# A change to a kernel

A Trainium2 kernel in Tile for eight cores. Each change is traced through the code before it is run; then its result is given, and at the end why.

## The inputs

From the reference program:

~~~python
D_MODEL = 1024
BATCH = 1
SEQ = 256
DEPTH = 2
HEAD_DIM = 64
BLK = 128
H_SB = 4
DIL_PATTERNS = ((128, 1), (512, 4), (2048, 16))
H_PER_DIL = 2
H_DIL = H_PER_DIL * len(DIL_PATTERNS)
H_SWA_Q = 6
H_SWA_KV = 2
SWA_WINDOW = 128
N_BUCKETS = 32
MAX_REL_DIST = 2048
N_SOFT_HEADS = H_DIL + H_SWA_Q
D_FF = 2816
RMS_EPS = 1e-6
ADA_CHUNKS = 9
IN_SPLITS = (H_SB * HEAD_DIM, H_SB * HEAD_DIM, H_SB * HEAD_DIM,
             H_DIL * HEAD_DIM, H_DIL * HEAD_DIM, H_DIL * HEAD_DIM,
             H_SWA_Q * HEAD_DIM, H_SWA_KV * HEAD_DIM, H_SWA_KV * HEAD_DIM,
             D_MODEL, D_MODEL, D_MODEL)
D_IN = sum(IN_SPLITS)
kernel_name = 'hybrid_sb_dilated_swa_macaron'
_drawn_inputs = setup_float32
def setup_float32(seed: int = 0) -> dict:
    key = jax.random.key(0)
    ks = jax.random.split(key, 18)
    f32 = jnp.float32
    nrm = lambda k, shape, scale: jax.random.normal(k, shape, f32) * scale
    return {
        'x': nrm(ks[0], (BATCH, SEQ, D_MODEL), 1.0),
        'c': nrm(ks[1], (BATCH, D_MODEL), 1.0),
        'w_ada': nrm(ks[2], (DEPTH, D_MODEL, ADA_CHUNKS * D_MODEL), 0.5 * D_MODEL ** -0.5),
        'b_ada': nrm(ks[3], (DEPTH, ADA_CHUNKS * D_MODEL), 0.02),
        'norm_gain': 1.0 + nrm(ks[4], (DEPTH, 3, D_MODEL), 0.05),
        'w_ffn_gate': nrm(ks[5], (DEPTH, 2, D_MODEL, D_FF), D_MODEL ** -0.5),
        'w_ffn_up': nrm(ks[6], (DEPTH, 2, D_MODEL, D_FF), D_MODEL ** -0.5),
        'w_ffn_down': nrm(ks[7], (DEPTH, 2, D_FF, D_MODEL), D_FF ** -0.5),
        'w_in': nrm(ks[8], (DEPTH, D_MODEL, D_IN), D_MODEL ** -0.5),
        'w_br_sb': nrm(ks[9], (DEPTH, H_SB * HEAD_DIM, D_MODEL), (H_SB * HEAD_DIM) ** -0.5),
        'w_br_dil': nrm(ks[10], (DEPTH, H_PER_DIL * HEAD_DIM, D_MODEL), (H_PER_DIL * HEAD_DIM) ** -0.5),
        'w_br_swa': nrm(ks[11], (DEPTH, H_SWA_Q * HEAD_DIM, D_MODEL), (H_SWA_Q * HEAD_DIM) ** -0.5),
        'w_out': nrm(ks[12], (DEPTH, D_MODEL, D_MODEL), D_MODEL ** -0.5),
        'sinks': nrm(ks[13], (DEPTH, H_SWA_Q), 0.5),
        'rel_bias': nrm(ks[14], (N_BUCKETS, N_SOFT_HEADS), 0.5),
        'final_gain': 1.0 + nrm(ks[15], (D_MODEL,), 0.05),
    }
def setup_float32(seed=0):
    import zlib
    import numpy as np
    out = dict(_drawn_inputs(seed))
    spreads = {}
    factors = {'norm_gain': 2.844, 'sinks': 8.0}
    for name, (base, spread) in spreads.items():
        noise = np.random.default_rng([zlib.crc32(name.encode()), seed]).standard_normal(out[name].shape)
        drawn = base * np.exp(spread * noise) if base else spread * noise
        out[name] = __import__('jax').numpy.asarray(drawn.astype(out[name].dtype))
    for name, factor in factors.items():
        out[name] = (out[name] * factor).astype(out[name].dtype)
    return out
def setup_inputs():
    return {k: jnp.asarray(v).astype(jnp.bfloat16) for k, v in setup_float32(0).items()}
~~~

## The kernel

This version passes the check below.

~~~python
import math
import numpy as np
import ml_dtypes
import concourse.bass as bass
from concourse import mybir
BF = mybir.dt.bfloat16
F32 = mybir.dt.float32
I32 = mybir.dt.int32
AF = mybir.ActivationFunctionType
OP = mybir.AluOpType
AX = mybir.AxisListType
G8 = [list(range(8))]
ALLC = ("core_a", "core_b", "hbm")
NEG = -1.0e9
EPS = 1e-6
ET = mybir.EngineType
ENGS = {ET.PE, ET.DVE, ET.Activation, ET.Pool, ET.SP}
FCH = (128, 128, 96)
XL = 1.8
NBANK = 6
DEP = mybir.DependencyInfo(mybir.DependencyClass.Sync, mybir.DependencyReason.DATA)
def input_shard_spec():
    return {
        "c": (None, ALLC),
        "w_ada": (None, ALLC, None),
        "w_ffn_gate": (None, None, None, ALLC),
        "w_ffn_up": (None, None, None, ALLC),
        "w_ffn_down": (None, None, ALLC, None),
    }
def _bucket(n):
    n = np.asarray(n)
    nf = np.maximum(n, 1).astype(np.float32)
    large = 16 + (np.log(nf / np.float32(16)) / np.float32(math.log(2048 / 16)) * np.float32(16)).astype(np.int32)
    return np.where(n < 16, n, np.minimum(large, 31))
def _constants():
    bf = ml_dtypes.bfloat16
    oh = np.zeros((8, 33, 4, 384), np.float32)
    flag = np.zeros((8, 128, 8), np.float32)
    for core in range(8):
        dil = core < 2
        for i in range(384):
            rel = 255 - i
            for u, g in enumerate((0, 2, 1)):
                if dil:
                    w, d = ((128, 1), (512, 4), (2048, 16))[g]
                    ok = rel >= 0 and rel % d == 0 and rel <= w
                else:
                    ok = g == 0 and 0 <= rel <= 127
                oh[core, int(_bucket(rel)) if ok else 32, u, i] = 1.0
            if rel < 1:
                oh[core, 32, 3, i] = 1.0
        flag[core, :, 0] = 0.0 if dil else -1.0e30
        flag[core, :, 1] = 1.0 if dil else 0.0
        flag[core, :, 2] = 0.0 if dil else 1.0
        flag[core, :, 3] = NEG if dil else 0.0
        flag[core, 0:64, 4] = 1.0
        flag[core, 64:128, 4] = -0.5
        flag[core, :, 5] = 0.125
        flag[core, :, 6] = 1.0
        flag[core, 0:64, 7] = 0.125
        flag[core, 64:128, 7] = 1.0
    idn = np.eye(128, dtype=np.float32)
    mats = np.stack([idn, idn[::-1]], axis=1).astype(bf)
    return oh.reshape(8, 33, 1536).astype(bf), flag, mats
def _rev(a):
    step, n = a.ap[-1]
    return bass.AP(tensor=a.tensor, offset=a.offset + (n - 1) * step, ap=[*[list(z) for z in a.ap[:-1]], [-step, n]])
def kernel(tc, ins, outs):
    nc = tc.nc
    oh_n, flag_n, mats_n = _constants()
    oh_d = nc.inline_tensor(oh_n, name="c_onehot")
    flag_d = nc.inline_tensor(flag_n, name="c_flag")
    mats_d = nc.inline_tensor(mats_n, name="c_mats")
    toep = nc.dram_tensor("toep", [1536], BF, kind="Internal")
    pid = nc.partition_id()
    sl = (pid + 6) % 8
    nt = sl // 6
    kv = sl // 3
    is7 = sl // 7
    f0 = pid * 128
    V = nc.vector
    S_ = nc.scalar
    flight, depth = [], [3]
    def load(out, in_):
        i = nc.sync.dma_start(out=out, in_=in_)
        if len(flight) >= depth[0]:
            tc.add_manual_dep(i.ins, flight[-depth[0]].ins.name, DEP, reason="pace")
        flight.append(i)
        return i
    def small(out, in_):
        nc.scalar.dma_start(out=out, in_=in_)
    with tc.sbuf_pool(name="w", bufs=1) as wp, tc.sbuf_pool(name="f", bufs=2) as fp, \
            tc.sbuf_pool(name="ad", bufs=2) as adp, tc.sbuf_pool(name="a", bufs=2) as ap, \
            tc.sbuf_pool(name="h", bufs=4) as hp, tc.psum_pool(name="ps", bufs=6) as pp, \
            tc.psum_pool(name="pb", bufs=1) as pbig, tc.manual_schedule(engines=ENGS):
        def bank(name, dt=F32):
            return pp.tile([128, 512 if dt == F32 else 1024], dt, tag="bank", name=name)
        def big(name):
            return pbig.tile([128, 1024], F32, tag="big", name=name)
        warm = wp.tile([1, 2], F32, name="warm")
        V.memset(warm[:], 0.0)
        S_.activation(warm[:, 1:2], warm[:, 0:1], AF.Tanh)
        cs = wp.tile([128, 1], BF, name="cs")
        load(cs[:], ins["c"].rearrange("o p -> p o"))
        ada = {0: adp.tile([128, 9216], BF, tag="ada", name="ada0")}
        def load_ada(l, a, b):
            for i in range(a, b):
                load(ada[l][:, i * 1024:(i + 1) * 1024], ins["w_ada"][l, :, i * 1024:(i + 1) * 1024])
        load_ada(0, 0, 2)
        mats = wp.tile([128, 2, 128], BF, name="mats")
        small(mats[:], mats_d[:])
        idn, anti = mats[:, 0, :], mats[:, 1, :]
        bad = wp.tile([72, 2, 128], BF, name="bad")
        small(bad[:], ins["b_ada"].rearrange("l (n p) -> n l p", p=128))
        gn = wp.tile([56, 128], BF, name="gn")
        small(gn[0:48, :], ins["norm_gain"].rearrange("l j (n p) -> (l j n) p", p=128))
        small(gn[48:56, :], ins["final_gain"].rearrange("(n p) -> n p", p=128))
        xo = wp.tile([128, 2, 128], BF, name="xo")
        small(xo[:], ins["x"][0].rearrange("(t p) n -> p t n", p=128)[:, :, bass.ds(f0, 128)])
        wg, wu, wd, win, wb, wo = {}, {}, {}, {}, {}, {}
        def load_gu(l, f):
            wg[l, f] = fp.tile([128, 8, 352], BF, tag="wg", name=f"wg{l}{f}")
            wu[l, f] = fp.tile([128, 8, 352], BF, tag="wu", name=f"wu{l}{f}")
            for w_, s_ in ((wg, "w_ffn_gate"), (wu, "w_ffn_up")):
                src = ins[s_][l, f].rearrange("(k p) n -> p k n", p=128)
                for a, b in ((0, 3), (3, 6), (6, 8)):
                    load(w_[l, f][:, a:b], src[:, a:b])
        def load_d(l, f):
            wd[l, f] = fp.tile([128, 3, 1024], BF, tag="wd", name=f"wd{l}{f}")
            for k in range(2):
                load(wd[l, f][:, k, :], ins["w_ffn_down"][l, f, 128 * k:128 * k + 128])
            load(wd[l, f][0:96, 2, :], ins["w_ffn_down"][l, f, 256:352])
        def load_attn(l):
            wi = ins["w_in"][l].rearrange("(k p) n -> p k n", p=128)
            w = win[l] = wp.tile([128, 8, 960], BF, name=f"win{l}")
            offs = [
                (0, sl * 64 + 1920 - nt * 1536), (64, sl * 64 + nt * 512),
                (128, kv * 64 + 2304 - nt * 1280 + is7 * 64), (192, sl * 64 + 256 + nt * 640),
                (256, pid * 64 + 1024), (320, pid * 64 + 1408),
                (384, kv * 64 + 2432 - nt * 1024 + is7 * 64), (448, sl * 64 + 512 + nt * 768), (512, pid * 64 + 1792),
            ]
            for d, o in offs:
                load(w[:, :, d:d + 64], wi[:, :, bass.ds(o, 64)])
            for b in range(3):
                for a in (0, 4):
                    load(w[:, a:a + 4, 576 + 128 * b:704 + 128 * b], wi[:, a:a + 4, bass.ds(f0 + 2560 + 1024 * b, 128)])
        def load_out(l):
            a = wb[l] = wp.tile([128, 8, 128], BF, name=f"wb{l}")
            cols = bass.ds(f0, 128)
            load(a[0:64, 0:2], ins["w_br_dil"][l].rearrange("(h d) n -> d h n", d=64)[:, :, cols])
            load(a[0:64, 2:8], ins["w_br_swa"][l].rearrange("(h d) n -> d h n", d=64)[:, :, cols])
            load(a[64:128, 2:6], ins["w_br_sb"][l].rearrange("(h d) n -> d h n", d=64)[:, :, cols])
            wo[l] = wp.tile([128, 8, 128], BF, name=f"wo{l}")
            for k in (0, 4):
                load(wo[l][:, k:k + 4], ins["w_out"][l].rearrange("(k p) n -> p k n", p=128)[:, k:k + 4, cols])
        load_gu(0, 0)
        load_d(0, 0)
        def attn_consts():
            fr = wp.tile([1, 1536], BF, name="fr")
            for g in range(4):
                pf = bank("pf")
                nc.tensor.matmul(pf[0:1, 0:384], rb[:, g:g + 1], oh[:, g * 384:(g + 1) * 384], start=True, stop=True)
                V.tensor_scalar(out=fr[:, g * 384:(g + 1) * 384], in0=pf[0:1, 0:384], scalar1=8.0, scalar2=None, op0=OP.mult)
            nc.gpsimd.dma_start(out=toep[:].unsqueeze(0), in_=fr[:])
            V.tensor_scalar(out=snf[:], in0=snk[:], scalar1=flag[:, 2:3], scalar2=flag[:, 3:4], op0=OP.mult, op1=OP.add)
            V.tensor_scalar(out=snf8[:], in0=snf[:], scalar1=8.0, scalar2=None, op0=OP.mult)
        ones_c = wp.tile([128, 1], BF, name="ones_c")
        V.memset(ones_c[:], 1.0)
        ones8 = wp.tile([8, 128], F32, name="ones8")
        V.memset(ones8[:], 1.0)
        halft = wp.tile([128, 256], F32, name="halft")
        V.memset(halft[:], 0.5)
        idf = wp.tile([128, 128], F32, name="idf")
        Fs = [wp.tile([128, 130], F32, name="F0"), wp.tile([128, 258], F32, name="F1")]
        for h in range(2):
            V.memset(Fs[h][:, 128 * (h + 1):128 * (h + 1) + 1], 1.0)
        csf = wp.tile([128, 4], F32, name="csf")
        sc = wp.tile([128, 2], BF, name="sc")
        S_.activation(csf[:, 0:1], cs[:], AF.Tanh, scale=0.5)
        V.tensor_scalar(out=csf[:, 1:2], in0=csf[:, 0:1], scalar1=0.5, scalar2=0.5, op0=OP.mult, op1=OP.add)
        V.tensor_tensor(out=csf[:, 2:3], in0=csf[:, 1:2], in1=cs[:], op=OP.mult)
        V.tensor_copy(out=sc[:, 0:1], in_=csf[:, 2:3])
        V.tensor_tensor(out=csf[:, 3:4], in0=csf[:, 2:3], in1=sc[:, 0:1], op=OP.subtract)
        V.tensor_copy(out=sc[:, 1:2], in_=csf[:, 3:4])
        flag = wp.tile([128, 8], F32, name="flag")
        rb = wp.tile([33, 4], BF, name="rb")
        oh = wp.tile([33, 1536], BF, name="oh")
        snk = wp.tile([128, 2], BF, name="snk")
        snf = wp.tile([128, 2], F32, name="snf")
        snf8 = wp.tile([128, 2], F32, name="snf8")
        Bt = wp.tile([128, 4, 256], BF, name="Bt")
        small(flag[:], flag_d[bass.ds(pid, 1)].rearrange("o p f -> (o p) f"))
        small(oh[:], oh_d[bass.ds(pid, 1)].rearrange("o p f -> (o p) f"))
        V.memset(rb[:], 0.0)
        V.memset(rb[32:33, :], NEG)
        for g, ho in enumerate(((sl + 6) % 12, pid + 4, pid + 2)):
            small(rb[0:32, g:g + 1], ins["rel_bias"][:, bass.ds(ho, 1)])
        for l in range(2):
            small(snk[:, l:l + 1], ins["sinks"][l:l + 1, bass.ds(sl % 6, 1)].broadcast_to([128, 1]))
        modf = wp.tile([128, 2, 72], F32, name="modf")
        mown = wp.tile([128, 2, 9], F32, name="mown")
        badT = wp.tile([128, 144], F32, name="badT")
        def mod_send(l, a, b):
            n = b - a
            pm = bank("pm")
            for i, c in enumerate(range(a, b)):
                nc.tensor.matmul(pm[:, 2 * i:2 * i + 2], ada[l][:, c * 128:(c + 1) * 128], sc[:], start=True, stop=True)
            ms = wp.tile([128, n], F32, name=f"ms{l}{a}")
            V.tensor_reduce(ms[:], pm[:, 0:2 * n].rearrange("p (f two) -> p f two", two=2), axis=AX.X, op=OP.add)
            mr = wp.tile([128, 8, n], F32, name=f"mr{l}{a}")
            with tc.collective(replica_groups=G8, shared_outs=[mr[:]], sems=1, stream="M") as cc:
                inc = cc.remote_dma_broadcast_einops(mr[:], ms[:], remote_sem=cc.sems[0], repeat="R p f -> S p R f")
                cc.wait_inc(cc.sems[0], inc, acquire=[mr[:]])
            return mr
        def mod_recv(mr, l, a, b):
            n = b - a
            ma = wp.tile([128, n], F32, name=f"ma{l}{a}")
            V.tensor_reduce(ma[:], mr[:].rearrange("p r f -> p f r"), axis=AX.X, op=OP.add)
            V.tensor_tensor(out=modf[:, l, a:b], in0=ma[:], in1=badT[:, l * 72 + a:l * 72 + b], op=OP.add)
            v = modf[:, l, a:b].rearrange("p (c r) -> p c r", r=8)
            V.tensor_copy(out=mown[:, l, a // 8:b // 8].unsqueeze(2), in_=v[:, :, bass.ds(pid, 1)])
        mr0 = mod_send(0, 0, 16)
        pb = bank("pb", BF)
        for l in range(2):
            nc.tensor.transpose(pb[:, l * 72:(l + 1) * 72], bad[:, l, :], idn[0:72, 0:72])
        nc.tensor.transpose(pb[:, 144:200], gn[:], idn[0:56, 0:56])
        V.tensor_copy(out=badT[:], in_=pb[:, 0:144])
        gown = wp.tile([128, 7], F32, name="gown")
        gall = wp.tile([128, 7, 8], F32, name="gall")
        V.tensor_copy(out=gall[:], in_=pb[:, 144:200].rearrange("p (a r) -> p a r", r=8))
        V.tensor_scalar(out=gown[:].unsqueeze(2), in0=gall[:, :, bass.ds(pid, 1)], scalar1=2.0, scalar2=None, op0=OP.mult)
        V.tensor_copy(out=idf[:], in_=idn)
        px = bank("px", BF)
        xs = []
        for h in range(2):
            nc.tensor.transpose(px[:, h * 128:(h + 1) * 128], xo[:, h, :], idn)
        for h in range(2):
            x0 = hp.tile([128, 128], F32, name="xT")
            V.tensor_copy(out=x0[:], in_=px[:, h * 128:(h + 1) * 128])
            xs.append(x0)
        s1 = wp.tile([128, 6], F32, name="s1")
        m2h = wp.tile([128, 6], F32, name="m2h")
        half = wp.tile([128, 3], F32, name="half")
        V.memset(half[:], 0.25)
        V.memset(half[:, 1:2], 0.5)
        def mod_own(l, a, b):
            mv = mown[:, l].rearrange("p (j t) -> p j t", t=3)
            j0, j1 = (a // 8 + 1) // 3, (b // 8 + 1) // 3
            i = slice(l * 3 + j0, l * 3 + j1)
            if j1 > j0:
                V.scalar_tensor_tensor(out=s1[:, i].unsqueeze(2), in0=mv[:, j0:j1, 1:2], scalar=1.0, in1=gown[:, i].unsqueeze(2), op0=OP.add, op1=OP.mult)
            j0, j1 = a // 24, b // 24
            i = slice(l * 3 + j0, l * 3 + j1)
            if j1 > j0:
                V.tensor_tensor(out=m2h[:, i].unsqueeze(2), in0=mv[:, j0:j1, 2:3], in1=half[:, j0:j1].unsqueeze(2), op=OP.mult)
        mod_recv(mr0, 0, 0, 16)
        mod_own(0, 0, 16)
        def st(ops, after="", out="", lat=0.0, get=0, put=0, big=0):
            return (ops.split(), after.split(), out, lat, get, put, big)
        def gather(x, pay, name, bufs, h):
            sq = hp.tile([128, 128], BF, name="sq")
            S_.activation(sq[:], x[:], AF.Square)
            W = pay.shape[-1]
            H = hp.tile([128, 8, W], BF, name=name, bufs=bufs)
            with tc.collective(replica_groups=G8, shared_outs=[H[:]], sems=1, stream=f"h{h}") as cc:
                inc = cc.remote_dma_broadcast_einops(H[:], pay[:], remote_sem=cc.sems[0], repeat="R p f -> S p R f")
                cc.wait_inc(cc.sems[0], inc, acquire=[H[:]])
            yield st("P.07 A.2", "x", "ss", lat=1.4, get=1, put=1)
            pq = bank("pq")
            nc.tensor.matmul(pq[0:1, 0:128], ones_c[:], sq[:], start=True, stop=True)
            sr = hp.tile([1, 128], F32, name="sr")
            S_.activation(sr[:], pq[0:1, 0:128], AF.Copy, bias=128 * EPS)
            ss = hp.tile([8, 128], F32, name="ss")
            with tc.collective(replica_groups=G8, shared_outs=[ss[:]], sems=1, stream=f"s{h}") as cc:
                inc = cc.remote_dma_broadcast_einops(ss[:], sr[:], remote_sem=cc.sems[0], repeat="R p f -> S (R p) f")
                cc.wait_inc(cc.sems[0], inc, acquire=[ss[:]])
            return H, ss
        def m0_col(l, jj):
            pay = hp.tile([128, 130], BF, name="pay")
            V.tensor_copy(out=pay[:, 128:130], in_=mown[:, l, 3 * jj:3 * jj + 1].broadcast_to([128, 2]))
            return pay
        def gather_h(x, pay, l, jj, h):
            i = l * 3 + jj
            V.tensor_scalar(out=pay[:, 0:128], in0=x[:], scalar1=s1[:, i:i + 1], scalar2=None, op0=OP.mult)
            return (yield from gather(x, pay, "H", 3, h))
        def col_scale(ss):
            yield st("P.1", "ss", "pc", get=1)
            pc = bank("pc")
            nc.tensor.matmul(pc[:, 0:1], ss[:], ones8[:, 0:1], start=True, stop=True)
            yield st("V.95", "pc", "rc", put=1)
            z = pc[:, 0:1]
            y = hp.tile([128, 5], F32, name="rc")
            V.tensor_scalar(out=y[:, 0:1].bitcast(I32), in0=z.bitcast(I32), scalar1=-0.5, scalar2=float(0x5F3759DF), op0=OP.mult, op1=OP.add)
            V.scalar_tensor_tensor(out=y[:, 1:2], in0=z, scalar=y[:, 0:1], in1=y[:, 0:1], op0=OP.mult, op1=OP.mult)
            V.scalar_tensor_tensor(out=y[:, 2:3], in0=y[:, 1:2], scalar=3.0, in1=y[:, 0:1], op0=OP.subtract, op1=OP.mult)
            V.scalar_tensor_tensor(out=y[:, 3:4], in0=z, scalar=y[:, 2:3], in1=y[:, 2:3], op0=OP.mult, op1=OP.mult)
            V.scalar_tensor_tensor(out=y[:, 4:5], in0=y[:, 3:4], scalar=12.0, in1=y[:, 2:3], op0=OP.subtract, op1=OP.mult)
            y = y[:, 4:5]
            return y
        def row_scale(y):
            yield st("P.25 A.16", "rc", "rs", get=1, put=1)
            pr = bank("pr")
            nc.tensor.matmul(pr[:, 0:128], y.broadcast_to([128, 128]), idf[:], start=True, stop=True)
            rs = hp.tile([128, 128], F32, name="rs")
            S_.copy(rs[:], pr[:, 0:128])
            return rs
        def residual(pz, x, i, nxt):
            pay = m0_col(*nxt) if nxt else None
            yield st("V.6 A.2", "pz", "x", put=1)
            xn = hp.tile([128, 128], F32, name="xT")
            V.scalar_tensor_tensor(out=xn[:], in0=pz[:, 0:128], scalar=m2h[:, i:i + 1], in1=x[:], op0=OP.mult, op1=OP.add)
            return xn, pay
        def bc3(rs, n, parts=128):
            return rs[0:parts].unsqueeze(1).broadcast_to([parts, n, 128])
        shared = {}
        def ffn(x, H, ss, l, f, jj, h, nxt):
            i = l * 3 + jj
            act = ap.tile([128, 3, 128], BF, name="act")
            nn = 129 if h == 0 else 128
            pgs, ts = [], {}
            def gates(c):
                n = FCH[c]
                yield st("P1.2", "H", f"g{c}", get=1)
                pg = bank("pg")
                for e, w_ in enumerate((wg[l, f], wu[l, f])):
                    for k in range(8):
                        nc.tensor.matmul(pg[0:n, 256 * e:256 * e + nn], w_[:, k, c * 128:c * 128 + n], H[:, k, 0:nn], start=(k == 0 and e == 0), stop=(k == 7 and e == 1))
                pgs.append(pg)
            def ev1(c):
                yield st("V.46 A.62" if h else "V.6 A.62", f"g{c} rs", f"e{c}", put=1)
                n, pg = FCH[c], pgs[c]
                pv = pg[0:n].rearrange("p (e f) -> p e f", e=2)
                if h == 0:
                    bc = ap.tile([128, 3], F32, name=f"bc{c}")
                    V.tensor_copy(out=bc[0:n, 0:2].unsqueeze(2), in_=pv[:, :, 128:129])
                    V.tensor_scalar(out=bc[0:n, 2:3], in0=pg[0:n, 128:129], scalar1=0.5, scalar2=None, op0=OP.mult)
                    shared[l, f, c] = bc
                bc = shared[l, f, c]
                t12 = ap.tile([128, 2, 128], F32, name="t12", bufs=3)
                V.tensor_tensor(out=t12[0:n], in0=pv[:, :, 0:128], in1=bc3(rs, 2, n), op=OP.mult)
                tb = ap.tile([128, 128], F32, name="t1b", bufs=3)
                S_.activation(tb[0:n], t12[0:n, 0], AF.Identity, bias=bc[0:n, 0:1])
                th = ap.tile([128, 128], F32, name="thf", bufs=3)
                S_.activation(th[0:n], t12[0:n, 0], AF.Tanh, bias=bc[0:n, 2:3], scale=0.5)
                ts[c] = t12, tb, th, bc
            def ev2(c):
                yield st("V.5", f"e{c}", f"a{c}")
                n = FCH[c]
                t12, tb, th, bc = ts[c]
                yy = ap.tile([128, 128], F32, name="yy")
                V.scalar_tensor_tensor(out=yy[0:n], in0=t12[0:n, 1], scalar=bc[0:n, 1:2], in1=tb[0:n], op0=OP.add, op1=OP.mult)
                V.scalar_tensor_tensor(out=act[0:n, c, :], in0=th[0:n], scalar=1.0, in1=yy[0:n], op0=OP.add, op1=OP.mult)
            pd = []
            def down(c):
                yield st("P.6", f"a{c}", f"d{c}", get=2 if c == 0 else 0)
                n = FCH[c]
                if c == 0:
                    pd.extend([bank("pda"), bank("pdb")])
                for m in range(8):
                    nc.tensor.matmul(pd[m // 4][:, m % 4 * 128:(m % 4 + 1) * 128], wd[l, f][0:n, c, m * 128:(m + 1) * 128], act[0:n, c, :], start=(c == 0 and m % 4 == 0), stop=(c == 2 and m % 4 == 3))
            yield from gates(0)
            rc = yield from col_scale(ss)
            rs = yield from row_scale(rc)
            yield from gates(1)
            yield from ev1(0)
            yield from gates(2)
            yield from ev1(1)
            yield from ev2(0)
            yield from down(0)
            yield from ev1(2)
            yield from ev2(1)
            yield from down(1)
            yield from ev2(2)
            yield from down(2)
            yield st("A.6", "d2", "D0", put=1)
            D = ap.tile([128, 8, 128], BF, name="D")
            S_.copy(D[:, 0:4].rearrange("p a b -> p (a b)"), pd[0][:])
            yield st("V.6", "d2", "D", lat=XL, put=1)
            V.tensor_copy(out=D[:, 4:8].rearrange("p a b -> p (a b)"), in_=pd[1][:])
            Rv = ap.tile([128, 8, 128], BF, name="Rv")
            with tc.collective(replica_groups=G8, shared_outs=[Rv[:]], sems=1, stream=f"h{h}") as cc:
                inc = cc.remote_dma_broadcast_einops(Rv[:], D[:], remote_sem=cc.sems[0], rearrange="R p S f -> S p R f")
                cc.wait_inc(cc.sems[0], inc, acquire=[Rv[:]])
            yield st("P.55", "D", "pz", get=1)
            pz = bank("pz")
            for r in range(8):
                nc.tensor.matmul(pz[:, 0:128], idn, Rv[:, r, :], start=(r == 0), stop=(r == 7))
            return (yield from residual(pz, x, i, nxt))
        m0b = wp.tile([128, 2, 8], BF, name="m0b")
        def v_bias(l):
            p = bank("pvb")
            for k in range(8):
                nc.tensor.matmul(p[:, 0:192], m0b[:, l, k:k + 1].broadcast_to([128, 128]), win[l][:, k, 384:576], start=(k == 0), stop=(k == 7))
            bv = wp.tile([128, 192], F32, name=f"bv{l}")
            S_.copy(bv[:], p[:, 0:192])
            return bv
        def attn(x, H, ss, l, h, nxt):
            w = win[l]
            nn = 129 if h == 0 else 128
            nk = h + 1
            wd_ = 128 * nk
            if h == 0:
                shared["K", l], shared["K2", l], shared["V", l] = [], [], []
            Ks, K2s, Vs = shared["K", l], shared["K2", l], shared["V", l]
            yield st("P.6", "H", "q2", get=1)
            pq = bank("pqk")
            pqv = pq[:, 0:387].rearrange("p (b f) -> p b f", f=129)
            def qk_mm(bs):
                for b in bs:
                    for k in range(8):
                        nc.tensor.matmul(pq[:, 129 * b:129 * b + nn], w[:, k, 128 * b:128 * b + 128], H[:, k, 0:nn], start=(k == 0 and b == 2), stop=(k == 7 and b == 1))
            qk_mm((2,))
            yield st("P1.2", "H", "q01")
            qk_mm((0, 1))
            rc = yield from col_scale(ss)
            rs = yield from row_scale(rc)
            yield st("V.5", "rs q01", "k2q")
            if h == 0:
                bq = ap.tile([128, 3], F32, name="bq")
                V.tensor_copy(out=bq[:].unsqueeze(2), in_=pqv[:, :, 128:129])
                shared["bq", l] = bq
            bq = shared["bq", l]
            qk = ap.tile([128, 3, 128], F32, name="qkf")
            qkb = hp.tile([128, 3, 128], BF, name="qkb")
            V.tensor_tensor(out=qk[:, 2], in0=pqv[:, 2, 0:128], in1=rs[:], op=OP.mult)
            V.tensor_scalar(out=qkb[:, 2], in0=qk[:, 2], scalar1=bq[:, 2:3], scalar2=None, op0=OP.add)
            V.tensor_tensor(out=qk[:, 0:2], in0=pqv[:, 0:2, 0:128], in1=bc3(rs, 2), op=OP.mult)
            yield st("A.35", "k2q", "qkA", put=1)
            S_.activation(qkb[:, 0], qk[:, 0], AF.Identity, bias=bq[:, 0:1])
            V.tensor_scalar(out=qkb[:, 1], in0=qk[:, 1], scalar1=bq[:, 1:2], scalar2=None, op0=OP.add)
            if h == 0:
                yield st("P.8 A.2", "H", "bv", get=1, put=1)
                shared["bv", l] = v_bias(l)
            bv = shared["bv", l]
            yield st("P.8", "H", "pv", get=1)
            pv = bank("pv")
            for k in range(8):
                nc.tensor.matmul(pv[:, 0:192], H[:, k, 0:128], w[:, k, 384:576], start=(k == 0), stop=(k == 7))
            yield st("P.06 A.2", "k2q", "k2", get=1, put=1)
            pk = bank("pk")
            nc.tensor.matmul(pk[0:64, 0:128], idn[:, 64:128], qkb[:, 2, :], start=True, stop=True)
            k2 = hp.tile([64, 128], BF, name="k2")
            S_.copy(k2[:], pk[0:64, 0:128])
            Ks.append(qkb)
            K2s.append(k2)
            yield st("P.6", "k2 qkA", "S", big=1)
            Sb = big("S")
            Sv = Sb[:].rearrange("p (g f) -> p g f", g=4)
            for e in range(2):
                nc.tensor.matmul(Sv[:, 2 * e:2 * e + 2, 0:wd_], anti, Bt[:, 2 * e:2 * e + 2, 256 - wd_:256], start=True, stop=False)
            for g, lo in ((2, 64), (3, 64), (0, 0), (1, 0)):
                for c in range(nk):
                    lh = qkb[lo:lo + 64, 0, :] if g != 1 else qkb[0:64, 2, :]
                    rh = Ks[c][lo:lo + 64, 1, :] if g != 1 else K2s[c][:]
                    nc.tensor.matmul(Sv[:, g, 128 * c:128 * c + 128], lh, rh, start=False, stop=(c == nk - 1 and g in (1, 3)))
            yield st("V.9" if h else "V.5", "S", "mx")
            mx = ap.tile([128, 4], F32, name="mx")
            V.tensor_reduce(mx[:, 0:1], Sv[:, 0:3, 0:wd_], axis=AX.XY, op=OP.max)
            V.tensor_scalar(out=mx[:, 1:2], in0=mx[:, 0:1], scalar1=snf8[:, l:l + 1], scalar2=-0.125, op0=OP.max, op1=OP.mult)
            u = ap.tile([128, 256], F32, name="u")
            S_.activation(u[:, 0:wd_], Sv[:, 3, 0:wd_], AF.Tanh, scale=-0.0625)
            yield st("A.95" if h else "A.7", "mx", "ex", big=-1)
            P = ap.tile([128, 4, 256], BF, name="P")
            den = ap.tile([128, 4], F32, name="den")
            S_.activation(P[:, 0:3, 0:wd_], Sv[:, 0:3, 0:wd_], AF.Exp, bias=mx[:, 1:2], scale=0.125, accum_out=den[:, 0:1])
            S_.activation(den[:, 1:2], snf[:, l:l + 1], AF.Exp, bias=mx[:, 1:2])
            yield st("V.26", "pv", "V", put=1)
            Vt = hp.tile([128, 192], BF, name="Vt")
            V.scalar_tensor_tensor(out=Vt[:], in0=pv[:, 0:192], scalar=rc, in1=bv[:], op0=OP.mult, op1=OP.add)
            Vs.append(Vt)
            yield st("V1.0" if h else "V.6", "mx", "sb")
            V.tensor_scalar(out=u[:, 0:wd_], in0=u[:, 0:wd_], scalar1=1.0, scalar2=None, op0=OP.add)
            F = Fs[h]
            V.tensor_tensor_scan(_rev(F[:, 0:wd_]), _rev(u[:, 0:wd_]), halft[:, 0:wd_], 1.0, OP.mult, OP.mult)
            V.scalar_tensor_tensor(out=P[:, 3, 0:wd_], in0=u[:, 0:wd_], scalar=2.0, in1=F[:, 1:wd_ + 1], op0=OP.subtract, op1=OP.mult)
            yield st("V.45", "ex", "dg")
            V.tensor_tensor(out=den[:, 2:3], in0=den[:, 0:1], in1=den[:, 1:2], op=OP.add)
            V.reciprocal(den[:, 3:4], den[:, 2:3])
            dg = ap.tile([128, 128], BF, name="dg")
            V.tensor_scalar(out=dg[:], in0=idn, scalar1=den[:, 3:4], scalar2=None, op0=OP.mult)
            yield st("P1.8", "H", "pgt", get=1)
            pgt = bank("pgt")
            for b in range(3):
                for k in range(8):
                    nc.tensor.matmul(pgt[:, 129 * b:129 * b + nn], w[:, k, 576 + 128 * b:704 + 128 * b], H[:, k, 0:nn], start=(k == 0 and b == 0), stop=(k == 7 and b == 2))
            pgv = pgt[:, 0:387].rearrange("p (b f) -> p b f", f=129)
            yield st("P.25", "sb dg", "ptb", get=1)
            pts = [None, bank("ptb")]
            def trans(gs):
                for g in gs:
                    for c in range(nk):
                        o = ((g % 2) * nk + c) * 128
                        nc.tensor.matmul(pts[g // 2][:, o:o + 128], P[:, g, c * 128:(c + 1) * 128], idn if g == 3 else dg[:], start=True, stop=True)
            PT = ap.tile([128, 4, 2, 128], BF, name="PT")
            trans((3, 2))
            yield st("A.5" if h else "A.3", "ptb", "PTb", put=1)
            S_.copy(PT[:, 2:4, 0:nk, :], pts[1][:, 0:256 * nk].rearrange("p (g c f) -> p g c f", g=2, c=nk))
            yield st("P.25", "dg", "pta", get=1)
            pts[0] = bank("pta")
            trans((0, 1))
            yield st("V.6" if h else "V.35", "pta", "PTa", put=1)
            V.tensor_copy(out=PT[:, 0:2, 0:nk, :], in_=pts[0][:, 0:256 * nk].rearrange("p (g c f) -> p g c f", g=2, c=nk))
            yield st("P.5" if h else "P.3", "PTa PTb V", "po", get=1)
            po = bank("po")
            for c in range(nk):
                nc.tensor.matmul(po[64:128, 0:128], Vs[c][:, 64:128], PT[:, 3, c, :], start=(c == 0), stop=(c == nk - 1))
            for g, vs in ((2, 1), (0, 0), (1, 2)):
                for c in range(nk):
                    nc.tensor.matmul(po[0:64, 0:128], Vs[c][:, 64 * vs:64 * vs + 64], PT[:, g, c, :], start=(g == 2 and c == 0), stop=(g == 1 and c == nk - 1))
            yield st("A.2", "po", "oT", lat=XL, put=1)
            oT = ap.tile([128, 128], BF, name="oT")
            S_.activation(oT[:], po[:, 0:128], AF.Copy, scale=flag[:, 4:5])
            O = ap.tile([128, 8, 128], BF, name="O")
            with tc.collective(replica_groups=G8, shared_outs=[O[:]], sems=1, stream=f"h{h}") as cc:
                inc = cc.remote_dma_broadcast_einops(O[:], oT[:], remote_sem=cc.sems[0], repeat="R p f -> S p R f")
                cc.wait_inc(cc.sems[0], inc, acquire=[O[:]])
            yield st("V.55 A.9", "pgt rs", "tg", put=1)
            if h == 0:
                gb = ap.tile([128, 3], F32, name="gb")
                V.tensor_scalar(out=gb[:].unsqueeze(2), in0=pgv[:, :, 128:129], scalar1=0.5, scalar2=None, op0=OP.mult)
                shared["gb", l] = gb
            gb = shared["gb", l]
            tg = ap.tile([128, 3, 128], F32, name="tg")
            V.tensor_tensor(out=tg[:], in0=pgv[:, :, 0:128], in1=bc3(rs, 3), op=OP.mult)
            for b in range(3):
                S_.activation(tg[:, b, :], tg[:, b, :], AF.Tanh, bias=gb[:, b:b + 1], scale=0.5)
            yield st("P.9", "oT", "br", get=2)
            A = wb[l]
            pbr = bank("pbr")
            pbs = bank("pbs")
            for r in range(2, 6):
                nc.tensor.matmul(pbs[:, 0:128], A[64:128, r, :], O[64:128, r, :], start=(r == 2), stop=(r == 5))
            for b, rr in ((0, (0, 1)), (1, (2, 3, 4, 5, 6, 7))):
                for r in rr:
                    nc.tensor.matmul(pbr[:, b * 128:(b + 1) * 128], A[0:64, r, :], O[0:64, r, :], start=(r == 0), stop=(r == 7))
            yield st("V1.1", "br tg", "mg", lat=XL, put=2)
            prod = ap.tile([128, 3, 128], F32, name="prod")
            V.scalar_tensor_tensor(out=prod[:, 0], in0=tg[:, 0], scalar=1.0, in1=pbs[:, 0:128], op0=OP.add, op1=OP.mult)
            V.scalar_tensor_tensor(out=prod[:, 1:3].rearrange("p b f -> p (b f)"), in0=tg[:, 1:3].rearrange("p b f -> p (b f)"), scalar=1.0, in1=pbr[:, 0:256], op0=OP.add, op1=OP.mult)
            mg = ap.tile([128, 128], BF, name="mg")
            V.tensor_tensor(out=prod[:, 0, :], in0=prod[:, 0, :], in1=prod[:, 1, :], op=OP.add)
            V.tensor_tensor(out=mg[:], in0=prod[:, 0, :], in1=prod[:, 2, :], op=OP.add)
            M = ap.tile([128, 8, 128], BF, name="M")
            with tc.collective(replica_groups=G8, shared_outs=[M[:]], sems=1, stream=f"h{h}") as cc:
                inc = cc.remote_dma_broadcast_einops(M[:], mg[:], remote_sem=cc.sems[0], repeat="R p f -> S p R f")
                cc.wait_inc(cc.sems[0], inc, acquire=[M[:]])
            yield st("P.55", "mg", "pz", get=1)
            pz = bank("pz")
            for k in range(8):
                nc.tensor.matmul(pz[:, 0:128], wo[l][:, k, :], M[:, k, :], start=(k == 0), stop=(k == 7))
            return (yield from residual(pz, x, l * 3 + 1, nxt))
        def final(x, h):
            y = hp.tile([128, 128], BF, name="y")
            V.tensor_scalar(out=y[:], in0=x[:], scalar1=gown[:, 6:7], scalar2=None, op0=OP.mult)
            yield st("P.1 V.2", "x", "yt", get=1, put=1)
            py = bank("py", BF)
            nc.tensor.transpose(py[:, 0:128], y[:], idn)
            yt = hp.tile([128, 128], BF, name="yt")
            V.tensor_copy(out=yt[:], in_=py[:, 0:128])
            Y, ss = yield from gather(x, yt, "Y", 2, h)
            rc = yield from col_scale(ss)
            yield st("V.7", "rc", "out")
            ot = hp.tile([128, 8, 128], BF, name="ot", bufs=2)
            V.tensor_scalar(out=ot[:, 0:4], in0=Y[:, 0:4], scalar1=rc, scalar2=None, op0=OP.mult)
            S_.activation(ot[:, 4:8], Y[:, 4:8], AF.Copy, scale=rc)
            nc.sync.dma_start(out=outs[0][0, h * 128:(h + 1) * 128, :], in_=ot[:].rearrange("p r f -> p (r f)"))
        mrs = {}
        def send(l, a, b):
            yield st(f"P{(b - a) * 0.027:.2f} V.2", "", f"M{l}{a}", lat=XL, get=1, put=1)
            mrs[l, a] = mod_send(l, a, b)
        def recv(l, a, b):
            yield st("V.5" if b - a < 30 else "V1.2", f"M{l}{a}", f"mod{l}{a}")
            mod_recv(mrs[l, a], l, a, b)
            mod_own(l, a, b)
            if a <= 24 < b:
                V.tensor_copy(out=m0b[:, l, :], in_=modf[:, l, 24:32])
        def net(h):
            x = xs[h]
            pay = m0_col(0, 0)
            yield st("V.3 A.2", "", "x")
            H, ss = yield from gather_h(x, pay, 0, 0, h)
            for l in range(2):
                x, pay = yield from ffn(x, H, ss, l, 0, 0, h, (l, 1))
                H, ss = yield from gather_h(x, pay, l, 1, h)
                x, pay = yield from attn(x, H, ss, l, h, (l, 2))
                H, ss = yield from gather_h(x, pay, l, 2, h)
                x, pay = yield from ffn(x, H, ss, l, 1, 2, h, (1, 0) if l == 0 else None)
                if l == 0:
                    H, ss = yield from gather_h(x, pay, 1, 0, h)
            yield from final(x, h)
        def consts():
            yield st("P.8 V1.5", "", "con", get=1, put=1)
            attn_consts()
        def table():
            nc.gpsimd.dma_start(out=Bt[:], in_=bass.AP(tensor=toep, offset=0, ap=[[1, 128], [384, 4], [1, 256]]))
            yield from ()
        def last_third():
            yield from send(0, 48, 72)
        def weights(l, f):
            load_gu(l, f)
            load_d(l, f)
            if f == 0:
                load_attn(1)
                load_out(1)
            yield from ()
        beside = {
            (0, 0, "pc"): consts,
            (0, 0, "d0"): lambda: send(0, 16, 48),
            (0, 0, "D0"): table,
            (0, 0, "pz"): lambda: recv(0, 16, 48),
            (1, 0, "pz"): lambda: weights(1, 0),
            (0, 1, "ptb"): last_third,
            (0, 1, "pz"): lambda: recv(0, 48, 72),
            (1, 1, "pz"): lambda: send(1, 0, 72),
            (0, 2, "pz"): lambda: recv(1, 0, 72),
            (1, 2, "pz"): lambda: weights(1, 1),
        }
        def placed(h):
            stage = -1
            for d in net(h):
                if (h, stage, d[2]) in beside:
                    yield from beside[h, stage, d[2]]()
                stage += d[2] == "x"
                yield d
        load_ada(0, 2, 6)
        load_attn(0)
        load_out(0)
        load_ada(0, 6, 9)
        load_gu(0, 1)
        load_d(0, 1)
        ada[1] = adp.tile([128, 9216], BF, tag="ada", name="ada1")
        load_ada(1, 0, 9)
        live, bigs, now = 0, 0, 0.0
        done = [{}, {}]
        free = {"P": 0.0, "V": 0.0, "A": 0.0}
        gens = [placed(0), placed(1)]
        nxt = [next(g) for g in gens]
        cnt = [{}, {}]
        while any(nxt):
            best = None
            for h in range(2):
                if nxt[h] is None:
                    continue
                ops, after, out, lat, get, put, bg = nxt[h]
                if live + get > NBANK or (bg > 0 and bigs):
                    continue
                if h == 1 and out[0] != "M" and cnt[0].get(out, 0) <= cnt[1].get(out, 0):
                    continue
                t0 = max([free[ops[0][0]]] + [done[h].get(a, done[1 - h].get(a, 0.0) if a[0] == "M" else 0.0) for a in after])
                key = (t0, h)
                if best is None or key < best[0]:
                    best = (key, h)
            assert best is not None, (nxt, live, bigs)
            (t0, _), h = best
            ops, after, out, lat, get, put, bg = nxt[h]
            live += get - put
            bigs += bg
            t = t0
            for o in ops:
                t = max(t, free[o[0]]) + float(o[1:])
                free[o[0]] = t
                t += 0.15
            done[h][out] = t + lat
            if out == "x":
                done[h]["H"] = t + XL
            nxt[h] = next(gens[h], None)
            cnt[h][out] = cnt[h].get(out, 0) + 1
~~~

## The check

Each version is built for the chip and then run in the instruction-level simulator with its race detector on. The run must end, and the outputs must be finite and agree with the reference within bounds. A version can fail by a data race, a semaphore race, a deadlock, NaN or inf, wrong values, a read of memory that it has not written, or a refusal by the build. The simulator fills memory that was never written with NaN and refuses most reads of bytes that still belong to an earlier tile. Tile gives a tile its slot at its first write; tiles of one tag take their slots in the order in which the code first writes them, while other ready work may be reordered; a deadlock over slots is found when the kernel is built. The race detector takes semaphore waits and drains, with what follows from them, as order. Queue order serves between TensorE's matmuls and transposes, except in the row-tile case below; on another engine it does not order a compute instruction's write after an earlier compute instruction's read, whatever the distance. It also counts as data races, when nothing orders them, two engines on one PSUM bank and 32-partition quadrant, reads included; two matmuls from different row tiles of one tiling mode into one bank and quadrant; and two Pool instructions in which different Q7 cores both read or both write the same 16 partitions, the cores being counted from each operand's start partition. A wait on an engine's compute instruction covers its earlier compute instructions. Most reads of SBUF or PSUM bytes last written under another tensor's name are refused, padding included.

## Change 1, to the kernel above

~~~diff
--- before.py
+++ after.py
@@ -155,13 +155,12 @@
                 load(wo[l][:, k:k + 4], ins["w_out"][l].rearrange("(k p) n -> p k n", p=128)[:, k:k + 4, cols])
         load_gu(0, 0)
         load_d(0, 0)
+        fr = wp.tile([1, 1536], BF, name="fr")
         def attn_consts():
-            fr = wp.tile([1, 1536], BF, name="fr")
             for g in range(4):
                 pf = bank("pf")
                 nc.tensor.matmul(pf[0:1, 0:384], rb[:, g:g + 1], oh[:, g * 384:(g + 1) * 384], start=True, stop=True)
                 V.tensor_scalar(out=fr[:, g * 384:(g + 1) * 384], in0=pf[0:1, 0:384], scalar1=8.0, scalar2=None, op0=OP.mult)
-            nc.gpsimd.dma_start(out=toep[:].unsqueeze(0), in_=fr[:])
             V.tensor_scalar(out=snf[:], in0=snk[:], scalar1=flag[:, 2:3], scalar2=flag[:, 3:4], op0=OP.mult, op1=OP.add)
             V.tensor_scalar(out=snf8[:], in0=snf[:], scalar1=8.0, scalar2=None, op0=OP.mult)
         ones_c = wp.tile([128, 1], BF, name="ones_c")
@@ -260,35 +259,29 @@
         def gather(x, pay, name, bufs, h):
             sq = hp.tile([128, 128], BF, name="sq")
             S_.activation(sq[:], x[:], AF.Square)
-            W = pay.shape[-1]
+            yield st("P.07 V.07", "x", "H", lat=XL, get=1, put=1)
+            lo, W = (129 if name == "H" else 128), 130
+            pq = bank("pq")
+            nc.tensor.matmul(pq[:, 0:1], sq[:], ones_c[:], start=True, stop=True)
+            V.tensor_scalar(out=pay[:, lo:W], in0=pq[:, 0:1].broadcast_to([128, W - lo]), scalar1=128 * EPS, scalar2=None, op0=OP.add)
             H = hp.tile([128, 8, W], BF, name=name, bufs=bufs)
             with tc.collective(replica_groups=G8, shared_outs=[H[:]], sems=1, stream=f"h{h}") as cc:
                 inc = cc.remote_dma_broadcast_einops(H[:], pay[:], remote_sem=cc.sems[0], repeat="R p f -> S p R f")
                 cc.wait_inc(cc.sems[0], inc, acquire=[H[:]])
-            yield st("P.07 A.2", "x", "ss", lat=1.4, get=1, put=1)
-            pq = bank("pq")
-            nc.tensor.matmul(pq[0:1, 0:128], ones_c[:], sq[:], start=True, stop=True)
-            sr = hp.tile([1, 128], F32, name="sr")
-            S_.activation(sr[:], pq[0:1, 0:128], AF.Copy, bias=128 * EPS)
-            ss = hp.tile([8, 128], F32, name="ss")
-            with tc.collective(replica_groups=G8, shared_outs=[ss[:]], sems=1, stream=f"s{h}") as cc:
-                inc = cc.remote_dma_broadcast_einops(ss[:], sr[:], remote_sem=cc.sems[0], repeat="R p f -> S (R p) f")
-                cc.wait_inc(cc.sems[0], inc, acquire=[ss[:]])
-            return H, ss
+            return H
         def m0_col(l, jj):
             pay = hp.tile([128, 130], BF, name="pay")
-            V.tensor_copy(out=pay[:, 128:130], in_=mown[:, l, 3 * jj:3 * jj + 1].broadcast_to([128, 2]))
+            V.tensor_copy(out=pay[:, 128:129], in_=mown[:, l, 3 * jj:3 * jj + 1])
             return pay
         def gather_h(x, pay, l, jj, h):
             i = l * 3 + jj
             V.tensor_scalar(out=pay[:, 0:128], in0=x[:], scalar1=s1[:, i:i + 1], scalar2=None, op0=OP.mult)
             return (yield from gather(x, pay, "H", 3, h))
-        def col_scale(ss):
-            yield st("P.1", "ss", "pc", get=1)
-            pc = bank("pc")
-            nc.tensor.matmul(pc[:, 0:1], ss[:], ones8[:, 0:1], start=True, stop=True)
-            yield st("V.95", "pc", "rc", put=1)
-            z = pc[:, 0:1]
+        def col_scale(H):
+            yield st("V1.1", "H", "rc")
+            z = hp.tile([128, 1], F32, name="z")
+            V.tensor_reduce(z[:], H[:, :, 129:130].rearrange("p r o -> p (r o)"), axis=AX.X, op=OP.add)
+            z = z[:]
             y = hp.tile([128, 5], F32, name="rc")
             V.tensor_scalar(out=y[:, 0:1].bitcast(I32), in0=z.bitcast(I32), scalar1=-0.5, scalar2=float(0x5F3759DF), op0=OP.mult, op1=OP.add)
             V.scalar_tensor_tensor(out=y[:, 1:2], in0=z, scalar=y[:, 0:1], in1=y[:, 0:1], op0=OP.mult, op1=OP.mult)
@@ -313,7 +306,7 @@
         def bc3(rs, n, parts=128):
             return rs[0:parts].unsqueeze(1).broadcast_to([parts, n, 128])
         shared = {}
-        def ffn(x, H, ss, l, f, jj, h, nxt):
+        def ffn(x, H, l, f, jj, h, nxt):
             i = l * 3 + jj
             act = ap.tile([128, 3, 128], BF, name="act")
             nn = 129 if h == 0 else 128
@@ -358,8 +351,8 @@
                     pd.extend([bank("pda"), bank("pdb")])
                 for m in range(8):
                     nc.tensor.matmul(pd[m // 4][:, m % 4 * 128:(m % 4 + 1) * 128], wd[l, f][0:n, c, m * 128:(m + 1) * 128], act[0:n, c, :], start=(c == 0 and m % 4 == 0), stop=(c == 2 and m % 4 == 3))
+            rc = yield from col_scale(H)
             yield from gates(0)
-            rc = yield from col_scale(ss)
             rs = yield from row_scale(rc)
             yield from gates(1)
             yield from ev1(0)
@@ -394,7 +387,7 @@
             bv = wp.tile([128, 192], F32, name=f"bv{l}")
             S_.copy(bv[:], p[:, 0:192])
             return bv
-        def attn(x, H, ss, l, h, nxt):
+        def attn(x, H, l, h, nxt):
             w = win[l]
             nn = 129 if h == 0 else 128
             nk = h + 1
@@ -402,6 +395,7 @@
             if h == 0:
                 shared["K", l], shared["K2", l], shared["V", l] = [], [], []
             Ks, K2s, Vs = shared["K", l], shared["K2", l], shared["V", l]
+            rc = yield from col_scale(H)
             yield st("P.6", "H", "q2", get=1)
             pq = bank("pqk")
             pqv = pq[:, 0:387].rearrange("p (b f) -> p b f", f=129)
@@ -412,7 +406,6 @@
             qk_mm((2,))
             yield st("P1.2", "H", "q01")
             qk_mm((0, 1))
-            rc = yield from col_scale(ss)
             rs = yield from row_scale(rc)
             yield st("V.5", "rs q01", "k2q")
             if h == 0:
@@ -555,14 +548,14 @@
             yield st("P.1 V.2", "x", "yt", get=1, put=1)
             py = bank("py", BF)
             nc.tensor.transpose(py[:, 0:128], y[:], idn)
-            yt = hp.tile([128, 128], BF, name="yt")
-            V.tensor_copy(out=yt[:], in_=py[:, 0:128])
-            Y, ss = yield from gather(x, yt, "Y", 2, h)
-            rc = yield from col_scale(ss)
+            yt = hp.tile([128, 130], BF, name="yt")
+            V.tensor_copy(out=yt[:, 0:128], in_=py[:, 0:128])
+            Y = yield from gather(x, yt, "Y", 2, h)
+            rc = yield from col_scale(Y)
             yield st("V.7", "rc", "out")
             ot = hp.tile([128, 8, 128], BF, name="ot", bufs=2)
-            V.tensor_scalar(out=ot[:, 0:4], in0=Y[:, 0:4], scalar1=rc, scalar2=None, op0=OP.mult)
-            S_.activation(ot[:, 4:8], Y[:, 4:8], AF.Copy, scale=rc)
+            V.tensor_scalar(out=ot[:, 0:4], in0=Y[:, 0:4, 0:128], scalar1=rc, scalar2=None, op0=OP.mult)
+            S_.activation(ot[:, 4:8], Y[:, 4:8, 0:128], AF.Copy, scale=rc)
             nc.sync.dma_start(out=outs[0][0, h * 128:(h + 1) * 128, :], in_=ot[:].rearrange("p r f -> p (r f)"))
         mrs = {}
         def send(l, a, b):
@@ -578,19 +571,22 @@
             x = xs[h]
             pay = m0_col(0, 0)
             yield st("V.3 A.2", "", "x")
-            H, ss = yield from gather_h(x, pay, 0, 0, h)
+            H = yield from gather_h(x, pay, 0, 0, h)
             for l in range(2):
-                x, pay = yield from ffn(x, H, ss, l, 0, 0, h, (l, 1))
-                H, ss = yield from gather_h(x, pay, l, 1, h)
-                x, pay = yield from attn(x, H, ss, l, h, (l, 2))
-                H, ss = yield from gather_h(x, pay, l, 2, h)
-                x, pay = yield from ffn(x, H, ss, l, 1, 2, h, (1, 0) if l == 0 else None)
+                x, pay = yield from ffn(x, H, l, 0, 0, h, (l, 1))
+                H = yield from gather_h(x, pay, l, 1, h)
+                x, pay = yield from attn(x, H, l, h, (l, 2))
+                H = yield from gather_h(x, pay, l, 2, h)
+                x, pay = yield from ffn(x, H, l, 1, 2, h, (1, 0) if l == 0 else None)
                 if l == 0:
-                    H, ss = yield from gather_h(x, pay, 1, 0, h)
+                    H = yield from gather_h(x, pay, 1, 0, h)
             yield from final(x, h)
         def consts():
             yield st("P.8 V1.5", "", "con", get=1, put=1)
             attn_consts()
+        def toep_store():
+            nc.gpsimd.dma_start(out=toep[:].unsqueeze(0), in_=fr[:])
+            yield from ()
         def table():
             nc.gpsimd.dma_start(out=Bt[:], in_=bass.AP(tensor=toep, offset=0, ap=[[1, 128], [384, 4], [1, 256]]))
             yield from ()
@@ -604,7 +600,8 @@
                 load_out(1)
             yield from ()
         beside = {
-            (0, 0, "pc"): consts,
+            (0, 0, "rc"): consts,
+            (0, 0, "rs"): toep_store,
             (0, 0, "d0"): lambda: send(0, 16, 48),
             (0, 0, "D0"): table,
             (0, 0, "pz"): lambda: recv(0, 16, 48),
@@ -661,7 +658,5 @@
                 free[o[0]] = t
                 t += 0.15
             done[h][out] = t + lat
-            if out == "x":
-                done[h]["H"] = t + XL
             nxt[h] = next(gens[h], None)
             cnt[h][out] = cnt[h].get(out, 0) + 1
~~~

### Trace

1. Hunks in order.
- `fr` is created outside `attn_consts`, and the store into `toep` leaves that function.
- `gather`: the separate `ss` collective and the `sr`, `ss` tiles go. `pq` becomes a [128,1] column, VectorE writes it into `pay`, and `H` is sent afterwards.
- `m0_col` writes only column 128.
- `col_scale` reduces column 129 of `H` into a new tile `z`; PSUM bank `pc` goes.
- `ffn` and `attn` call `col_scale(H)` first.
- `final`: `yt` is 130 wide, and `Y` is read through `0:128`.
- `net` loses `ss`. `toep_store` is added. `beside` keys become "rc" and "rs". The special setting of `done[h]["H"]` goes.

2. Is the new square sum in the right orientation? `x` is feature on partition, token on column. `nc.tensor.matmul(pq[:, 0:1], sq[:], ones_c[:], ...)` computes sq.T @ ones, so output partition t holds the sum over this core's 128 features for token t. The old `pc` was ss.T @ ones8, also token on partition. Eight cores each add `128 * EPS`, giving 1024·EPS as before. The reduce over `H[:, :, 129:130]` adds eight numbers per token, so `z` equals the old `pc` up to rounding.

3. How much does bf16 cost? Each core's partial is rounded to bf16, at most about 2^-9 relative. The eight roundings partly cancel in the sum, and the reciprocal root halves the relative error, so about 0.02 to 0.1 percent remains in a row scale. The payload columns carry the same bf16 rounding on every element, so this adds little. The reduce output `z` is F32, so no low-precision accumulation arises.

4. Is every byte of the payload written before the send? For "H": `pay[:, 0:128]` from `gather_h`, `pay[:, 128:129]` from `m0_col`, and `pay[:, lo:W]` with lo = 129, W = 130. That is 128 + 1 + 1 = 130 columns. For "Y": `yt[:, 0:128]` by the copy, then lo = 128 writes columns 128 and 129. Column 129 of `Y` is the sum in both cases. The broadcast is coded after all three writers, and Tile adds the waits. `nxt` is None only for the last `ffn`, where `final` supplies `yt`, so no None payload reaches `gather`.

5. Do matmuls now read column 129 as data? They read `H[:, k, 0:nn]` with nn 129 or 128, and `v_bias` reads `m0b`. Column 128 still holds the shift column. Closed.

6. Operand legality. The `pay` write has one PSUM input, fp32, read by VectorE with a step of 0 or a single element, and a bf16 SBUF output. Column 129 starts at byte 258, a multiple of 2, which is what the Trainium skill's SBUF page asks of an operand start. `z.bitcast(I32)` is on a 4-byte tile. `scalar_tensor_tensor` with in0=z and in1=y has two SBUF inputs, both starting at partition 0, so the different-quadrant hazard of the VectorE page does not apply.

7. Does `H[:, :, 129:130].rearrange("p r o -> p (r o)")` build? The dims are r with step 130 count 8, and o with step 1 count 1. A size-1 dim merges into one dim of step 130, count 8, expressible as an access pattern. Whether the helper folds a trailing size-1 dim is not printed; the pattern itself is legal, so no fault is shown.

8. Same-engine order on VectorE: reduce into `z`, then five dependent ops. The VectorE page warns that queue order does not make a read-after-write safe. Both tiles are pool tiles, and Tile records the accesses and generates the semaphores.

9. Which waits left with the `ss` collective? PE waited on `ss` for `pc`, and VectorE waited on `pc`. Now VectorE reads `H`, whose `cc.wait_inc(..., acquire=[H[:]])` precedes it. `gates(0)` and `qk_mm` depend on the same acquire. Each collective still has its own `sems=1` on stream `h0` or `h1`; no wait is shared.

10. Cross-core progress. On each core `pay` is written before the VectorE reduce of the same half, because the "H" stage precedes "rc". A core stalled in `rc` waits only for peers' earlier code. `consts` comes between "H" and "rc" for half 0: VectorE then waits on PE `pf`, which needs `rb` and `oh`, loaded on the ACT queue long before. No cycle is visible.

11. The host scheduling loop. First trips: `next` gives "x" for each half; `stage` goes to 0 when that "x" is met. Next "H" (after "x"), then "rc": key (0, 0, "rc") matches and `consts` runs. Then "g0", then "rs": `toep_store` runs, emitting its DMA with no yield. Its `fr` was filled when "con" was resumed, earlier in code. Then `table` at (0, 0, "D0") comes later still, as "D0" follows "d2". The store to `toep` precedes the read of it in code, the same pair on the same Pool path and DRAM tensor as before; the Trainium skill orders DMAs only by completion semaphore, which Tile generates from the tracked accesses.

12. A middle trip: after `residual`, "x" is followed by "H", which sets `done[h]["H"]` to t + XL before any "q2" or "rc" uses it. So removing the special line leaves no stale value. For half 1, the count rule compares "H" and "rc" with half 0, which yields the same sequence. The last trip: `final` yields "yt", "H", "rc", "out"; each name exists for both halves. No remaining stage names "ss" or "pc".

13. PSUM count. "H" takes and returns one bank, `pq`, in the same stage, and VectorE reads it there. `col_scale` takes none now. `consts` counts one for four successive `pf`, each read right away by a VectorE op that comes next, so banks free in order. No growth over 6.

14. Slots and space. `H` keeps 3 buffers of 8·130·2 = 2080 bytes. `Y` grows by 32 bytes a buffer, `yt` by 4 before padding, and `z` is small; four `sr` and four `ss` of 512 bytes go. The fourth `H` (half 1, attention, if halves alternate) takes the slot of half 0's first, whose readers are the gates and `rc` of a finished `ffn`. `pay` has 4 slots; at most two halves hold one each plus one in flight.

15. Weighing. No step leads to a fault. The riskiest new access is VectorE's read of column 129 of `H`, landed by peers; `cc.wait_inc(cc.sems[0], inc, acquire=[H[:]])` closes it, and `pay[:, lo:W]` closes its having been written. The residual doubt is the size-1 merge in step 7, a build matter. The version is forecast to pass.

Verdict before the run: it passes the check (chance of passing: 86 in 100).

### Result

The version passed the check.

## Why change 1 passed

A near version produced NaN or inf:

~~~text
concourse.bass_interp.WorkerFailure: Worker process crashed during simulation: 1 (exit code 1)
Worker 1 raised bass_rust.NonfiniteError: pay_297 has 1 nan elements, 0.005918560606060606%
~~~

From that version to this one:

~~~diff
--- before.py
+++ after.py
@@ -261,8 +261,8 @@
             S_.activation(sq[:], x[:], AF.Square)
             yield st("P.07 V.07", "x", "H", lat=XL, get=1, put=1)
-            W = pay.shape[-1]
+            lo, W = (129 if name == "H" else 128), 130
             pq = bank("pq")
             nc.tensor.matmul(pq[:, 0:1], sq[:], ones_c[:], start=True, stop=True)
-            V.tensor_scalar(out=pay[:, W - 2:W].bitcast(F32), in0=pq[:, 0:1], scalar1=128 * EPS, scalar2=None, op0=OP.add)
+            V.tensor_scalar(out=pay[:, lo:W], in0=pq[:, 0:1].broadcast_to([128, W - lo]), scalar1=128 * EPS, scalar2=None, op0=OP.add)
             H = hp.tile([128, 8, W], BF, name=name, bufs=bufs)
             with tc.collective(replica_groups=G8, shared_outs=[H[:]], sems=1, stream=f"h{h}") as cc:
@@ -271,6 +271,6 @@
             return H
         def m0_col(l, jj):
-            pay = hp.tile([128, 132], BF, name="pay")
-            V.tensor_copy(out=pay[:, 128:130], in_=mown[:, l, 3 * jj:3 * jj + 1].broadcast_to([128, 2]))
+            pay = hp.tile([128, 130], BF, name="pay")
+            V.tensor_copy(out=pay[:, 128:129], in_=mown[:, l, 3 * jj:3 * jj + 1])
             return pay
         def gather_h(x, pay, l, jj, h):
@@ -281,6 +281,5 @@
             yield st("V1.1", "H", "rc")
             z = hp.tile([128, 1], F32, name="z")
-            W = H.shape[-1]
-            V.tensor_reduce(z[:], H[:, :, W - 2:W].bitcast(F32).rearrange("p r o -> p (r o)"), axis=AX.X, op=OP.add)
+            V.tensor_reduce(z[:], H[:, :, 129:130].rearrange("p r o -> p (r o)"), axis=AX.X, op=OP.add)
             z = z[:]
             y = hp.tile([128, 5], F32, name="rc")
~~~

The easiest place to break was how the token sum rides inside the bf16 payload. `V.tensor_scalar(out=pay[:, lo:W], in0=pq[:, 0:1].broadcast_to([128, W - lo]), ...)` keeps it right: the sum is converted to bf16, so column 129 holds an ordinary finite bf16 number, and `V.tensor_reduce(z[:], H[:, :, 129:130]...)` reads it at that dtype into an F32 `z`.

The near version wrote the fp32 sum through `pay[:, W - 2:W].bitcast(F32)` and read it back with the same bitcast. Each half of that word is then also a bf16 element of `pay`. The low half is arbitrary mantissa bits, and when its eight exponent bits are all ones with a nonzero fraction it reads as NaN. The message fits: 1 of 128 × 132 = 16896 elements is 0.0059186 percent, so `pay_297` was judged as bf16 over its whole 132-column tile. That rule comes from the message.

The sum itself was probably finite, and a push moves bytes, so a chip would probably read the fp32 back intact (not run). Here, in `pay`, column 128 comes from `m0_col`, column 129 from `gather`, columns 0 to 127 from `gather_h`; in `yt`, `final` writes columns 0 to 127 and `gather` the last two, so nothing unwritten is sent.

The trace in hindsight. The forecast was right. Step 3 bears on what separates this version from the near one, since it takes the sum as a value rounded to bf16; step 2 settles the orientation. Step 4's count of 128 + 1 + 1 columns is true, but the near version's 128 + 2 + 2 columns were all written as well. Step 9 is false in putting each collective on stream `h0` or `h1`: the one in `mod_send` is on stream `M`. Step 3 is false in "at most about 2^-9 relative": bf16 has seven fraction bits, so rounding to nearest errs by up to 2^-8; the root halves that to 2^-9, about 0.2 percent at worst, above its "0.02 to 0.1 percent". The pass shows that the rounding which occurred in this run is tolerated by the check.

Step 15 named arrival and initialisation of column 129 as the risk; the number format of those bytes, which broke the near version, appears in step 3, as a matter of rounding. Step 7 left a guess about the size-1 merge; the result settles that it builds.

To carry over. When a value of a wider dtype is packed by bitcast into a payload that is sent as bf16, check whether either half can read as NaN or inf as bf16; storing it as a bf16 number avoids that refusal, at a rounding of up to 2^-8 to be weighed against the bounds.
